# A change to a kernel

A Trainium2 kernel in raw Bass. Each change is traced through the code before it is run; then its result is given, and at the end why.

## The inputs

From the reference program:

~~~python
D_MODEL = 1024
BATCH = 1
SEQ = 512
DEPTH = 1
HEAD_DIM = 64
N_HEADS_NSA = 8
N_KV_NSA = 2
G_NSA = N_HEADS_NSA // N_KV_NSA
N_HEADS_SWA = 8
N_KV_SWA = 2
G_SWA = N_HEADS_SWA // N_KV_SWA
D_NSA = N_HEADS_NSA * HEAD_DIM
D_SWA = N_HEADS_SWA * HEAD_DIM
D_MIX = D_NSA + D_SWA
N_HEADS_TOTAL = N_HEADS_NSA + N_HEADS_SWA
KV_NSA = N_KV_NSA * HEAD_DIM
KV_SWA = N_KV_SWA * HEAD_DIM
N_NSA_BRANCHES = 3
IN_SPLITS = (D_NSA,) + (KV_NSA,) * (2 * N_NSA_BRANCHES) + (N_HEADS_NSA * N_NSA_BRANCHES, D_SWA, KV_SWA, KV_SWA)
N_IN = sum(IN_SPLITS)
CMP_LEN = 32
CMP_STRIDE = 16
CMP_HIDDEN = 256
SEL_LEN = 64
SEL_TOPK = 16
SEL_CHUNK = 64
NSA_WINDOW = 512
SWA_WINDOW = 128
BLOCK_Q = 128
N_EXPERTS = 16
N_GROUPS = 4
EXPERTS_PER_GROUP = N_EXPERTS // N_GROUPS
TOP_K = 2
D_EXPERT = 512
EPS = 1e-6
NEG_INF = -1e30
ATTN_SCALE = HEAD_DIM ** -0.5
kernel_name = 'hybrid_nsa_swa_sink_grouped_moe_adaln'
~~~

The reference program's inputs, by name, type and shape:

~~~text
x: float32 [1, 512, 1024]
c: float32 [1, 1024]
w_router: float32 [1024, 16]
ada_w: float32 [1, 1024, 6144]
ada_b: float32 [1, 6144]
norm1_g: float32 [1, 1024]
norm2_g: float32 [1, 1024]
w_in: float32 [1, 1024, 2072]
w_out: float32 [1, 1024, 1024]
nsa_q_gain: float32 [1, 64]
nsa_k_gain: float32 [1, 3, 64]
cmp_pos_k: float32 [1, 32, 64]
cmp_pos_v: float32 [1, 32, 64]
cmp_w1_k: float32 [1, 2048, 256]
cmp_w2_k: float32 [1, 256, 64]
cmp_w1_v: float32 [1, 2048, 256]
cmp_w2_v: float32 [1, 256, 64]
swa_q_gain: float32 [1, 64]
swa_k_gain: float32 [1, 64]
swa_sinks: float32 [1, 8]
beta_nsa: float32 [1, 512]
beta_swa: float32 [1, 512]
moe_w1: float32 [1, 16, 1024, 512]
moe_w3: float32 [1, 16, 1024, 512]
moe_w2: float32 [1, 16, 512, 1024]
~~~

## The kernel

This version passes the check below. Parts that the changes do not touch are left out, as marked.

~~~python
from contextlib import ExitStack
import concourse.bass as bass
from concourse import mybir
ALU = mybir.AluOpType
ACT = mybir.ActivationFunctionType
AX = mybir.AxisListType
F32 = mybir.dt.float32
BF16 = mybir.dt.bfloat16
I32 = mybir.dt.int32
U32 = mybir.dt.uint32
P = 128
T, D = 512, 1024
TT = T // P
KD = D // P
DH = 64
HN, HS, KV = 8, 8, 2
GQ = HN // KV
NK = 32
CMP_LEN, CMP_STRIDE, CMP_HID = 32, 16, 256
NC = (T - CMP_LEN) // CMP_STRIDE + 1
SWA_WINDOW = 128
NE, NG, EPG, DE = 16, 4, 4, 512
EPS = 1e-6
NEG = -1e30
ROUND = 2.0 ** 23
CHUNK = 4096
C_QN, C_KC, C_VC, C_KSL, C_VSL, C_KW, C_VW, C_GATE, C_QS, C_KS, C_VS = (
    0, 512, 640, 768, 896, 1024, 1152, 1280, 1304, 1816, 1944)
N_IN = 2072
KA = 5
W_GROUPS = [(0, 512), (512, 512), (1024, 280), (1304, 512), (1816, 256)]
R_QN, R_QS, R_KSL, R_KW, R_KS, N_R = 0, 8, 16, 18, 20, 22
NSA_UNITS = [[(3, 0, 0, 512, 0)], [(3, 1, 0, 512, 0)],
             [(0, 0, 0, 128, 0), (2, 0, 128, 384, 0)], [(0, 1, 0, 128, 0), (2, 1, 128, 384, 0)],
             [(1, 0, 0, 256, 0), (1, 1, 256, 256, 0)]]
SWA_UNITS = [[(0, 2, 0, 128, 0), (1, 2, 128, 256, 0)], [(2, 2, 0, 256, 128), (3, 2, 256, 256, 256)]]
NU, SU = len(NSA_UNITS), len(SWA_UNITS)
N_UNITS = GQ * (NU + SU)
SWA_SLOT = (0, 2, 3, 4)
BT = 32
NT = P // BT
HB, DN = DE // NT, D // NT
MIN_BLOCKS = 2
MAXB = (2 * T) // BT + MIN_BLOCKS * NE
N_ROWS = -(-(MAXB + 2) * BT // P) * P
def decoder_layer(nc, x, c, w_router, ada_w, ada_b, norm1_g, norm2_g, w_in, w_out, nsa_q_gain, nsa_k_gain,
# ... lines 47 to 51 left out
    with ctx:
        def sb(name, shape, dt=F32):
            return ctx.enter_context(nc.sbuf_tensor(name, shape, dt))
        def sem(name):
            return ctx.enter_context(nc.semaphore(name))
        x_sb = sb("x_sb", [P, TT, D])
        featT = sb("featT", [P, KD, T])
# ... lines 59 to 61 left out
        acc = pool_sb[:, 7 * CHUNK:8 * CHUNK].rearrange("p (b n) -> p b n", b=2)
# ... lines 63 to 68 left out
        vrow = sb("vrow", [40, P])
        vcol = sb("vcol", [P, 40])
# ... lines 71 to 75 left out
        ident = sb("ident", [P, P])
        ones = sb("ones", [P, P])
# ... lines 78 to 80 left out
        mod_col = sb("mod_col", [P, 4 * KD])
# ... lines 82 to 88 left out
        def view(at, *shape):
            n = 1
            for d in shape:
                n *= d
            v = att[:, at[0]:at[0] + n]
            at[0] += n
            if len(shape) == 2:
                v = v.rearrange("p (a b) -> p a b", a=shape[0])
            if len(shape) == 3:
                v = v.rearrange("p (a b c) -> p a b c", a=shape[0], b=shape[1])
            return v
        at = [0]
# ... lines 101 to 142 left out
        at = [5120]
# ... lines 144 to 162 left out
        xg = blkbuf[0:BT, 0:D]
# ... lines 164 to 171 left out
        xs = nc.dram_tensor("expert_rows", (N_ROWS, D), F32, kind="Internal").ap()
        wr = sb("wr", [P, KD, NE])
# ... lines 174 to 179 left out
        SLOT = (3, 0, 6)
        def chunk_of(slot, m, k):
            c = SLOT[slot] + m
            return pool_sb[:, c * CHUNK:(c + 1) * CHUNK].rearrange("p (k n) -> p k n", k=k)
        exp_w13 = [pool_sb[:, c * CHUNK:(c + 2) * CHUNK].rearrange("p (m k n) -> p m k n", m=2, k=KD) for c in SLOT]
        exp_w2 = [chunk_of(slot, 2, NT) for slot in range(3)]
        S2 = [ctx.enter_context(nc.psum_tensor(f"score{i}", [P, 2, 512], F32)) for i in range(2)]
        banks = [S2[0][:, 0, :], S2[0][:, 1, :], S2[1][:, 0, :], S2[1][:, 1, :]]
        banks += [ctx.enter_context(nc.psum_tensor(f"bank{i}", [P, 512], F32))[:, :] for i in range(4, 8)]
        s_small = sem("s_small")
# ... lines 190 to 217 left out
        n_o = sem("n_o")
        w_o = sem("w_o")
# ... lines 220 to 273 left out
        s_wr = sem("s_wr")
# ... lines 275 to 281 left out
        o_x = sem("o_x")
# ... lines 283 to 296 left out
        r_chain = sem("r_chain")
# ... lines 298 to 318 left out
        m_y = sem("m_y")
        m_ye = sem("m_ye")
        c_g = [sem(f"c_g{i}") for i in range(TT)]
        out_t = out[0].rearrange("(i p) d -> p i d", p=P)
        x_t = x[0].rearrange("(i p) d -> p i d", p=P)
        ada_t = ada_w[0].rearrange("(k p) n -> k p n", p=P)
        win_t = w_in[0].rearrange("(k p) n -> p k n", p=P)
        KSRC = [(C_KSL, R_KSL, 2), (C_KW, R_KW, 3), (C_KS, R_KS, 5)]
        V_COL = {0: C_VSL, 1: C_VW, 2: C_VS}
        def unit_of(u):
            if u < GQ * NU:
                return u // NU, u % NU, NSA_UNITS[u % NU]
            i, j = (u - GQ * NU) // SU, (u - GQ * NU) % SU
            return GQ + i, j, SWA_UNITS[j]
        def slope_of(t, b):
            return slopes_nsa[b * GQ + t] if t < GQ else slopes_swa[b * GQ + t - GQ]
        def slot_of(t):
            return t % 2 if t < GQ else SWA_SLOT[t - GQ]
        def width(segs):
            return segs[-1][2] + segs[-1][3]
        def sq_heads(at0, nh):
            return sqf[:, at0:at0 + TT * nh * DH].rearrange("p (i h d) -> p i h d", i=TT, h=nh)
        block = ctx.enter_context(nc.Block())
        N_ZERO = N_ROWS // P
        def blocks_of(eng, e):
            lo = eng.value_load(block_start[0:1, bass.ds(e, 1)], min_val=0, max_val=MAXB - MIN_BLOCKS)
            hi = eng.value_load(block_start[0:1, bass.ds(e + 1, 1)], min_val=MIN_BLOCKS, max_val=MAXB)
            return lo, hi
        def all_blocks(eng):
            return eng.value_load(block_start[0:1, NE:NE + 1], min_val=MIN_BLOCKS * NE, max_val=MAXB)
        def block_pairs(eng):
            return eng.value_load(block_start[0:1, NE + 1:NE + 2], min_val=MIN_BLOCKS * NE // 2, max_val=MAXB // 2)
        N_SMALL = 16 * (7 + 12)
        def ada1_slot(k, w):
            at = stage[:, k, 0:2 * w] if k < 3 else ring[:, 1, (k - 3) * 2 * KA * P:(k - 3) * 2 * KA * P + 2 * w]
            return at.rearrange("p (s n) -> p s n", s=2)
        def ada1_cols(part):
            return slice(0, KA * P) if part == 0 else slice(KA * P, D)
        X_BANK = (4, 5, 0, 1, 2, 6, 7, 6)
        def pj_bank(g, i):
            return banks[i] if g == 1 else banks[4 + i]
        @block.sync
        def _(sp):
            sp.dma_start(vrow[0:8, :], c.rearrange("a (r n) -> (a r) n", n=P)).then_inc(s_c, 16)
            sp.dma_start(vrow[8:16, :], norm1_g.rearrange("a (r n) -> (a r) n", n=P)).then_inc(s_c, 16)
            for i in range(TT):
                sp.dma_start(x_sb[:, i, :], x_t[:, i, :]).then_inc(s_x[i], 16)
            def load_ada1(part, k):
                cols = ada1_cols(part)
                src = ada_t[k, :, 0:2 * D].rearrange("p (s n) -> p s n", s=2)[:, :, cols]
                sp.dma_start(ada1_slot(k, cols.stop - cols.start), src).then_inc(s_ada1[k], 16)
            for k in range(KD):
                load_ada1(0, k)
            for g, (c0, w) in enumerate(W_GROUPS[:2]):
                sp.dma_start(w_stage[:, g, 0:KA, 0:w], win_t[:, 0:KA, c0:c0 + w]).then_inc(s_wa[g], 16)
            for b in range(2):
                half = slice(b * GQ * DH, (b + 1) * GQ * DH)
                sp.dma_start(vrow[24:28, b * DH:(b + 1) * DH], beta_nsa[0, half].rearrange("(i d) -> i d", d=DH)).then_inc(s_small, 16)
                sp.dma_start(vrow[28:32, b * DH:(b + 1) * DH], beta_swa[0, half].rearrange("(i d) -> i d", d=DH)).then_inc(s_small, 16)
            for n, pos in enumerate((cmp_pos_k, cmp_pos_v)):
                sp.dma_start(pos_row[:, n * P:(n + 1) * P], pos[0].rearrange("(l b) d -> l (b d)", b=2)).then_inc(s_small, 16)
            for k in range(KD):
                sp.wait_ge(s_ada_used, k + 1)
                load_ada1(1, k)
            for g, (c0, w) in enumerate(W_GROUPS[:3]):
                k0 = KA if g < 2 else 0
                sp.dma_start(w_stage[:, g, k0:KD, 0:w], win_t[:, k0:KD, c0:c0 + w]).then_inc(s_win[g], 16)
            def load_ada(n):
                g, k = n // KD, n % KD
                sp.wait_ge(s_ada_used, max(n + 6, KD + 3))
                sp.dma_start(stage[:, n % 3, :], ada_t[k, :, g * 2048:(g + 1) * 2048]).then_inc(s_ada_w[n % 3], 16)
            for n in range(KD, 3 * KD):
                load_ada(n)
            sp.wait_ge(s_pj, 5 * TT)
            for n, (w1, w2) in enumerate(((cmp_w1_k, cmp_w2_k), (cmp_w1_v, cmp_w2_v))):
                sp.dma_start(cmp_w1[:, n * CMP_LEN // 2:(n + 1) * CMP_LEN // 2, :], w1[0].rearrange("(l p) n -> p l n", p=P)).then_inc(s_cw, 16)
                sp.dma_start(cmp_w2[:, 2 * n:2 * n + 2, :], w2[0].rearrange("(b p) n -> p b n", p=P)).then_inc(s_cw, 16)
            sp.dma_start(wr[:], w_router.rearrange("(k p) n -> p k n", p=P)).then_inc(s_wr, 16)
            sp.wait_ge(t_zero, 1)
            for g in range(N_ZERO):
                sp.dma_start(xs[g * P:(g + 1) * P, :].rearrange("p (a n) -> p a n", n=2 * P),
                             zeros_f[:].unsqueeze(1).broadcast_to([P, D // (2 * P), 2 * P])).then_inc(s_rows, 16)
            sp.wait_ge(s_kcv, 1)
            for g in range(2):
                for b in range(2):
                    rows = w_out[0, g * 512 + b * 256:g * 512 + (b + 1) * 256, :]
                    sp.dma_start(w_out_sb[b * DH:(b + 1) * DH, 4 * g:4 * g + 4, :], rows.rearrange("(i d) n -> d i n", d=DH)).then_inc(s_wo, 16)
            MOE_W = (moe_w1, moe_w3, moe_w2)
            def load_matrix(e, m):
                done = e_w2[e % 3] if m == 2 else e_w13[e % 3]
                sp.dma_start(chunk_of(e % 3, m, DE // P if m == 2 else KD),
                             MOE_W[m][0, e].rearrange("(k p) n -> p k n", p=P)).then_inc(done, 16)
            load_matrix(1, 2)
            sp.wait_ge(a_pv, N_UNITS)
            for m in range(3):
                load_matrix(0, m)
            load_matrix(2, 1)
            sp.wait_ge(o_pj, 2 * TT)
            load_matrix(1, 0)
            load_matrix(1, 1)
            sp.wait_ge(o_x, 2 * TT)
# ... lines 420 to 430 left out
            for i in range(TT):
                sp.wait_ge(o_fin, i + 1)
                sp.dma_start(out_t[:, i, :], x_sb[:, i, :]).then_inc(s_out, 16)
            sp.wait_ge(s_out, 16 * TT)
        @block.scalar
        def _(act):
            def step(ins):
                step.n += 1
                ins.then_inc(s_act, 1)
                act.wait_ge(s_act, step.n)
            step.n = 0
            act.dma_start(vrow[16:24, :], norm2_g.rearrange("a (r n) -> (a r) n", n=P)).then_inc(s_small, 16)
            act.wait_ge(s_acc0, 1)
            act.dma_start(acc[0:1, 0, :], ada_b[0:1, 0:2048]).then_inc(s_ada_b0, 16)
            gains = [nsa_q_gain[0:1], nsa_k_gain[0, 0:1], nsa_k_gain[0, 1:2], nsa_k_gain[0, 2:3], swa_q_gain[0:1], swa_k_gain[0:1]]
            for n, g in enumerate(gains):
                for b in range(2):
                    act.dma_start(gain_row[n:n + 1, b * DH:(b + 1) * DH], g).then_inc(s_small, 16)
            act.wait_ge(s_cc, 1)
            nc.scalar.activation(cond_e[:], vcol[:, 0:8], ACT.Exp, scale=-1.0).then_inc(s_ce, 1)
            for i in range(TT):
                act.wait_ge(s_x[i], 16)
                nc.scalar.activation(norm_x[:, i, :], x_sb[:, i, :], ACT.Square, accum_out=ssq[:, i:i + 1]).then_inc(s_ssq, 1)
            act.wait_ge(s_rs, 1)
            for i in range(TT):
                nc.scalar.activation(norm_x[:, i, :], x_sb[:, i, :], ACT.Copy, scale=rstd[:, i:i + 1]).then_inc(s_nx, 1)
            act.dma_start(sinks[:], swa_sinks.broadcast_to([P, HS])).then_inc(s_sinks, 16)
            act.wait_ge(s_acc0, 2)
            act.dma_start(acc[0:1, 1, :], ada_b[0:1, 2048:4096]).then_inc(s_ada_b, 16)
            for k in range(KA, KD):
                act.wait_ge(s_tr, k - KA + 1 if k < KD - 1 else KD)
                nc.scalar.activation(featT[:, k, :], banks[X_BANK[k]], ACT.Copy).then_inc(s_raw, 1)
            def modulated(k, src):
                nc.scalar.activation(featT[:, k, :], src, ACT.Identity, scale=mod_col[:, k:k + 1],
                                     bias=mod_col[:, 8 + k:9 + k]).then_inc(s_u_a, 1)
            act.wait_ge(s_modc, 1)
            for k in range(1, KA, 2):
# ... lines 468 to 472 left out
            for g, (c0, n) in enumerate(W_GROUPS):
                for i in range(1, TT, 2):
                    act.wait_ge(s_pj, g * TT + i + 1)
                    nc.scalar.activation(proj[:, i, c0:c0 + n], pj_bank(g, i)[:, 0:n], ACT.Copy).then_inc(s_pje_a, 1)
                act.wait_ge(s_pje_v, 2 * (g + 1))
                act.wait_ge(s_pje_a, 2 * (g + 1))
# ... lines 479 to 487 left out
            act.wait_ge(s_cols, 1)
            nc.scalar.activation(gates[:], proj[:, :, C_GATE:C_GATE + 3 * HN], ACT.Exp, scale=-1.0).then_inc(s_gexp, 1)
            for n in range(4):
                act.wait_ge(s_zt, n + 1)
                nc.scalar.activation(zT[0:DH, n, :], banks[2 + n][0:DH, :], ACT.Copy)
                nc.scalar.activation(zT[DH:P, n, 0:T - 1], banks[2 + n][DH:P, 1:T], ACT.Copy).then_inc(s_zT, 1)
            for n in range(3):
                act.wait_ge(s_kt, n + 1)
                nc.scalar.activation(kT[:, n, :], banks[n % 2], ACT.Copy,
                                     scale=gain_col[:, KSRC[n][2]:KSRC[n][2] + 1]).then_inc(s_kT, 1)
            act.wait_ge(s_hid, 1)
            for n in range(2):
                nc.scalar.activation(hid[0:KV * NC, n * CMP_HID:(n + 1) * CMP_HID], banks[4 + n][0:KV * NC, 0:CMP_HID],
                                     ACT.Gelu_apprx_tanh).then_inc(s_gelu, 1)
            act.wait_ge(s_hidt, 1)
            nc.scalar.activation(hidT[:], banks[6][:, 0:4 * KV * NC], ACT.Copy).then_inc(s_hidT, 1)
            act.wait_ge(s_kcc, 1)
            for v in range(KV):
# ... lines 506 to 513 left out
            def queries_T(t):
                act.wait_ge(a_qt, t + 1)
                gain = 0 if t < GQ else 4
                Y = banks[6 + (t if t < GQ else GQ) % 2]
                nc.scalar.activation(qT[:, slot_of(t), :], Y, ACT.Copy, scale=gain_col[:, gain:gain + 1]).then_inc(a_qT, 1)
            def out_T(t):
                last = NU * (t + 1) if t < GQ else GQ * NU + SU * (t - GQ + 1)
                act.wait_ge(a_pv, last)
                O = banks[6 + t % 2]
                nc.scalar.activation(squares[:, t, :], O, ACT.Square)
                nc.scalar.activation(featT[:, t, :], O, ACT.Copy, scale=vcol[:, 24 + t:25 + t]).then_inc(n_o if t < GQ else w_o, 1)
            def exps(u):
                t, j, segs = unit_of(u)
                act.wait_ge(a_m, u + 1)
                for b in range(2):
                    for n, (q, r, off, w, k0) in enumerate(segs):
                        p = probs[:, u % 3, b, off:off + w]
                        m = nc.scalar.activation(p, p, ACT.Exp, scale=-1.0, bias=nmax[:, u % 3, b, n:n + 1],
                                                 accum_out=sums[:, u % 3, b, n:n + 1])
                if t >= GQ:
                    m = nc.scalar.activation(esink[:, u % 3], esink[:, u % 3], ACT.Exp)
                m.then_inc(a_p, 1)
            def evac(u):
                t, j, segs = unit_of(u)
                act.wait_ge(a_t, u + 1)
                if u >= 2:
                    act.wait_ge(a_pv, u - 1)
                nc.scalar.activation(probsT[:, u % 2, 0, 0:width(segs)], banks[4][:, 0:width(segs)], ACT.Copy).then_inc(a_ev_a, 1)
            def cmp_exp(t):
                act.wait_ge(c_m, t + 1)
                for b in range(2):
                    m = nc.scalar.activation(scm[:, :, b, :], scm[:, :, b, :], ACT.Exp, scale=slope_of(t, b))
                m.then_inc(c_e, 1)
            def cmp_T(t):
                act.wait_ge(c_t, t + 1)
                nc.scalar.activation(pcT[0:2 * NK, :], banks[6 + t % 2][0:2 * NK, :], ACT.Copy).then_inc(c_T, 1)
            queries_T(0)
            exps(0)
# ... lines 552 to 571 left out
            def scaled(j):
                act.wait_ge(o_pj, j + 1)
                if j >= 2:
                    act.wait_ge(o_x, j - 1)
                nc.scalar.activation(o_tmp[:, j % 2, :], banks[2 * (j % 2)], ACT.Copy, scale=orstd[:, j // 2:j // 2 + 1]).then_inc(o_a, 1)
            def squares2(j):
                act.wait_ge(o_x, j + 1)
                i, h = j // 2, j % 2
                nc.scalar.activation(junk2[:, 0:512], x_sb[:, i, h * 512:(h + 1) * 512], ACT.Square,
                                     accum_out=ssq2h[:, h, i:i + 1]).then_inc(r_sq, 1)
                act.wait_ge(r_sq, j + 1)
            def x2_T(j):
                act.wait_ge(r_tr, j + 1)
                i = j // 2
                nc.scalar.activation(featT[:, 0:4, i * P:(i + 1) * P], banks[4].rearrange("p (k t) -> p k t", k=4), ACT.Copy).then_inc(r_ev_a, 1)
            def x_hat(i):
                act.wait_ge(r_rs, i + 1)
                nc.scalar.activation(norm_x[:, i, :], x_sb[:, i, :], ACT.Copy, scale=rstd2[:, i:i + 1]).then_inc(r_xh, 1)
            for j in range(2 * TT):
                scaled(j)
# ... lines 592 to 602 left out
            def xg_load(g):
                act.dma_start(xg_in, xs[bass.ds(g * BT, BT), :]).then_inc(s_xg, 16)
            def block_of_rows(g):
                act.wait_ge(m_h1, g + 1)
                nc.scalar.activation(silu, banks[0][:, 0:HB], ACT.Silu).then_inc(m_si, 1)
                act.wait_ge(m_cp, g + 3)
                xg_load(g + 3)
# ... lines 610 to 621 left out
        def _(pool):
# ... lines 623 to 692 left out
            def store_rows(y, g, n):
                pool.wait_ge(m_ye, g + 2)
                pool.dma_start(xs[bass.ds(g * BT, BT), :].rearrange("r (h n) -> h r n", h=NT), y).then_inc(s_ys[n], 16)
            with pool.Fori(0, pairs - 1) as m:
                for n in range(2):
# ... lines 698 to 709 left out
        def _(dve):
            def step(ins):
                step.n += 1
                ins.then_inc(s_dve, 1)
                dve.wait_ge(s_dve, step.n)
            step.n = 0
            dve.wait_ge(s_ct, 1)
            nc.vector.tensor_copy(vcol[:, 0:16], banks[7][:, 0:16]).then_inc(s_cc, 1)
            dve.wait_ge(s_ce, 1)
            step(nc.vector.tensor_scalar(cond_e[:], cond_e[:], 1.0, None, ALU.add))
# ... lines 720 to 722 left out
            def ada1(part, k):
                dve.wait_ge(s_ada1[k], 16 * (part + 1))
                if part == 0 and k == 0:
                    dve.wait_ge(s_ada_b0, 16)
                if part + k > 0:
                    dve.wait_ge(s_ada_used, KD * part + k)
                cols = ada1_cols(part)
                a = acc[:, 0, :].rearrange("p (s n) -> p s n", s=2)[:, :, cols]
                nc.vector.scalar_tensor_tensor(out=a, in0=ada1_slot(k, cols.stop - cols.start), scalar=cond[:, k:k + 1],
                                               in1=a, op0=ALU.mult, op1=ALU.add).then_inc(s_ada_used, 1)
            def mod1_columns(k0, k1):
                n = k1 - k0
                nc.vector.scalar_tensor_tensor(out=mod_col[:, k0:k1], in0=banks[3][:, 2 * k0 + n:2 * k1], scalar=1.0, in1=vcol[:, 8 + k0:8 + k1],
                                               op0=ALU.add, op1=ALU.mult)
                nc.vector.tensor_copy(mod_col[:, 8 + k0:8 + k1], banks[3][:, 2 * k0:2 * k0 + n]).then_inc(s_modc, 1)
            for k in range(KD):
                ada1(0, k)
# ... lines 740 to 750 left out
                ada1(1, k)
            dve.wait_ge(s_mod, 2)
            mod1_columns(KA, KD)
            dve.wait_ge(s_modc, 2)
            dve.wait_ge(s_raw, KD - KA)
            for k in range(KA, KD, 2):
                nc.vector.tensor_scalar(featT[:, k, :], featT[:, k, :], mod_col[:, k:k + 1], mod_col[:, 8 + k:9 + k],
                                        ALU.mult, ALU.add).then_inc(s_u_v, 1)
            dve.wait_ge(s_small_t, 1)
            nc.vector.tensor_copy(vcol[:, 16:32], banks[3][:, 48:64])
            nc.vector.tensor_copy(gain_col[:], banks[3][:, 64:70])
            nc.vector.tensor_copy(pos_col[:], banks[3][:, 96:96 + CMP_LEN]).then_inc(s_cols, 1)
            def ada(n):
                g, k = n // KD, n % KD
                dve.wait_ge(s_ada_w[n % 3], 16 * ((n - KD - (n - 2) % 3) // 3 + 1))
                if k == 0:
                    if g < 2:
                        dve.wait_ge(s_ada_b, 16)
                    else:
                        dve.wait_ge(s_ada_b2, 16)
                dve.wait_ge(s_ada_used, n + KD)
                nc.vector.scalar_tensor_tensor(out=acc[:, g % 2, :], in0=stage[:, n % 3, :], scalar=cond[:, k:k + 1],
                                               in1=acc[:, g % 2, :], op0=ALU.mult, op1=ALU.add).then_inc(s_ada_used, 1)
            n = KD
            for g, (c0, w) in enumerate(W_GROUPS):
                for i in range(0, TT, 2):
# ... lines 777 to 782 left out
                    for _ in range(2):
                        if n < 3 * KD:
                            ada(n)
                            n += 1
                            if n == 2 * KD:
                                dve.wait_ge(s_mod, 3)
                                nc.vector.tensor_copy(gate1_row[:, 0:512], banks[0][:])
                                nc.vector.tensor_copy(gate1_row[:, 512:1024], banks[1][:])
                                nc.vector.tensor_copy(mod_col[:, 24:32], banks[2][:, 0:8]).then_inc(s_modc, 1)
                            if n == 3 * KD:
                                dve.wait_ge(s_mod, 4)
                                for h in range(NT):
                                    at0 = (h * DN) % 512
                                    nc.vector.tensor_copy(gate2_part[h * BT:(h + 1) * BT, :],
                                                          banks[h * DN // 512][h * BT:(h + 1) * BT, at0:at0 + DN])
                                nc.vector.scalar_tensor_tensor(
                                    out=mod_col[:, 16:24], in0=banks[2][:, 0:8], scalar=1.0, in1=vcol[:, 16:24],
                                    op0=ALU.add, op1=ALU.mult).then_inc(s_modc, 1)
            dve.wait_ge(s_sq, 5)
            nc.vector.tensor_reduce(hstat[:, :, R_KS:R_KS + 2], sq_heads(1024, 2), AX.X, ALU.add).then_inc(s_hred, 1)
            dve.wait_ge(s_hred, 5)
            nc.vector.tensor_scalar(hrstd[:], hstat[:], 1.0 / DH, EPS, ALU.mult, ALU.add).then_inc(s_hms, 1)
            dve.wait_ge(s_gexp, 1)
            step(nc.vector.tensor_scalar(gates[:], gates[:], 1.0, None, ALU.add))
            step(nc.vector.reciprocal(gates[:], gates[:]))
            g4 = gates[:].rearrange("p i (h b) -> p i h b", b=3)
            step(nc.vector.tensor_tensor(g4[:, :, :, 0], g4[:, :, :, 0], rowok[:].unsqueeze(2).broadcast_to([P, TT, HN]), ALU.mult))
            dve.wait_ge(s_hrs, 1)
            for n, (c0, r0, _) in enumerate(KSRC):
                nc.vector.tensor_tensor(khat[:, n, :, :].rearrange("p i (v d) -> p i v d", v=KV),
                                        proj[:, :, c0:c0 + KV * DH].rearrange("p i (v d) -> p i v d", v=KV),
                                        hrstd[:, :, r0:r0 + KV].unsqueeze(3).broadcast_to([P, TT, KV, DH]), ALU.mult).then_inc(s_khat, 1)
            dve.wait_ge(s_zT, 4)
            for n in range(4):
# ... lines 817 to 832 left out
            dve.wait_ge(s_kcsq, 2)
            nc.vector.tensor_scalar(kcss[0:NC, 0:2], kcss[0:NC, 0:2], 1.0 / DH, EPS, ALU.mult, ALU.add).then_inc(s_kcms, 1)
            dve.wait_ge(s_kcrs, 1)
            dve.wait_ge(s_kcc, 1)
# ... lines 837 to 839 left out
            def chain(ins, sem, base):
                chain.n += 1
                ins.then_inc(sem, 1)
                dve.wait_ge(sem, base + chain.n)
            chain.n = 0
            def ac(ins):
                chain(ins, a_chain, 0)
# ... lines 847 to 852 left out
            def queries(t):
                c0, r0 = (C_QN, R_QN) if t < GQ else (C_QS, R_QS)
                g = t % GQ
                if t >= 2:
                    dve.wait_ge(a_qt, t - 1)
                q = proj[:, :, c0:c0 + HN * DH].rearrange("p i (b g d) -> p i b g d", b=2, g=GQ)[:, :, :, g, :]
                rs = hrstd[:, :, r0:r0 + HN].rearrange("p i (b g) -> p i b g", b=2)[:, :, :, g]
                nc.vector.tensor_tensor(qhat[t % 2].rearrange("p i (b d) -> p i b d", b=2), q,
                                        rs.unsqueeze(3).broadcast_to([P, TT, 2, DH]), ALU.mult).then_inc(a_q, 1)
            def masked(u):
                t, j, segs = unit_of(u)
# ... lines 864 to 902 left out
            def evac(u):
                t, j, segs = unit_of(u)
                dve.wait_ge(a_t, u + 1)
                if u >= 2:
                    dve.wait_ge(a_pv, u - 1)
                nc.vector.tensor_copy(probsT[:, u % 2, 1, 0:width(segs)], banks[5][:, 0:width(segs)]).then_inc(a_ev_v, 1)
            def cmp_masked(t):
                dve.wait_ge(c_s, t + 1)
                if t > 0:
                    dve.wait_ge(c_t, t)
                Y = banks[6 + t % 2][:, 0:TT * 2 * NK].rearrange("p (i b n) -> p i b n", i=TT, b=2)
                ac(nc.vector.tensor_tensor(scm, Y, strip_c.unsqueeze(2).broadcast_to([P, TT, 2, NK]), ALU.add))
                ac(nc.vector.tensor_reduce(cmax[:], scm, AX.X, ALU.max, negate=True))
                nc.vector.tensor_tensor(scm, scm, cmax[:].unsqueeze(3).broadcast_to([P, TT, 2, NK]), ALU.add).then_inc(c_m, 1)
            def cmp_weights(t):
                dve.wait_ge(c_e, t + 1)
                ac(nc.vector.tensor_reduce(cfac[:], scm, AX.X, ALU.add))
                ac(nc.vector.reciprocal(cfac[:], cfac[:]))
                g = gates[:].rearrange("p i (b g c) -> p i b g c", b=2, g=GQ)[:, :, :, t, 0]
                ac(nc.vector.tensor_tensor(cfac[:], cfac[:], g, ALU.mult))
                nc.vector.tensor_tensor(scm, scm, cfac[:].unsqueeze(3).broadcast_to([P, TT, 2, NK]), ALU.mult).then_inc(c_w, 1)
            def add_squares(n):
                if n < GQ:
                    dve.wait_ge(n_o, n + 1)
                else:
                    dve.wait_ge(w_o, n - GQ + 1)
                first = n // GQ * GQ
                add_squares.n += 1
                nc.vector.tensor_tensor(squares[:, first, :], squares[:, first, :], squares[:, n, :], ALU.add).then_inc(o_sq, 1)
                dve.wait_ge(o_sq, add_squares.n)
# ... lines 933 to 973 left out
            def residual1(j):
                i, h = j // 2, slice((j % 2) * 512, (j % 2 + 1) * 512)
                dve.wait_ge(o_a, j + 1)
                t = o_tmp[:, j % 2, :]
                chain(nc.vector.scalar_tensor_tensor(out=t, in0=banks[2 * (j % 2) + 1], scalar=orstd[:, TT + i:TT + i + 1], in1=t,
                                                     op0=ALU.mult, op1=ALU.add), r_chain, 0)
                chain(nc.vector.tensor_tensor(t, t, gate1_row[:, h], ALU.mult), r_chain, 0)
                nc.vector.tensor_tensor(x_sb[:, i, h], x_sb[:, i, h], t, ALU.add).then_inc(o_x, 1)
            def mean_square(i):
                dve.wait_ge(r_sq, 2 * i + 2)
                chain(nc.vector.tensor_tensor(ssq2[:, i:i + 1], ssq2h[:, 0, i:i + 1], ssq2h[:, 1, i:i + 1], ALU.add), r_chain, 0)
                nc.vector.tensor_scalar(rstd2[:, i:i + 1], ssq2[:, i:i + 1], 1.0 / D, EPS, ALU.mult, ALU.add).then_inc(r_ms, 1)
            def x2_T(j):
                dve.wait_ge(r_tr, j + 1)
                i = j // 2
                nc.vector.tensor_copy(featT[:, 4:8, i * P:(i + 1) * P], banks[5].rearrange("p (k t) -> p k t", k=4)).then_inc(r_ev_v, 1)
            def logits_T(i):
                dve.wait_ge(r_lt, i + 2)
                if i > 0:
                    dve.wait_ge(r_lg, i)
                nc.vector.tensor_copy(lgT[:], banks[6][:, i * P:(i + 1) * P]).then_inc(r_ltc, 1)
            def logits(i):
                dve.wait_ge(r_lg, i + 1)
                dve.wait_ge(r_rs, i + 1)
                if i == 0:
                    dve.wait_ge(r_ltc, 1)
                nc.vector.scalar_tensor_tensor(out=aff[:, i, :], in0=banks[7][:, i * NE:(i + 1) * NE], scalar=rstd2[:, i:i + 1], in1=bias_row[:],
                                               op0=ALU.mult, op1=ALU.add).then_inc(r_aff, 1)
# ... lines 1002 to 1018 left out
            def ch(ins):
                chain(ins, r_chain, 0)
            def g4(v):
                return v.rearrange("p i (g e) -> p (i g) e", e=EPG)
            def flat(v):
                return v.rearrange("p i g -> p (i g)")
            def over(v, n):
                return v.unsqueeze(2).broadcast_to([P, v.shape[1], n])
# ... lines 1027 to 1034 left out
            def first_max(onehot, scores, best, work, count):
                ch(nc.vector.tensor_reduce(best, scores, AX.X, ALU.max))
                ch(nc.vector.tensor_tensor(work, scores, over(best, EPG), ALU.is_equal))
                ch(nc.vector.tensor_tensor(work, work, descend.unsqueeze(1).broadcast_to([P, count, EPG]), ALU.mult))
                ch(nc.vector.tensor_reduce(flat(cmax4)[:, 0:count], work, AX.X, ALU.max))
                ch(nc.vector.tensor_tensor(onehot, work, over(flat(cmax4)[:, 0:count], EPG), ALU.is_equal))
# ... lines 1041 to 1076 left out
            def rows_in(g):
                dve.wait_ge(s_xg, g * 16 + 16)
                if not (isinstance(g, int) and g == 0):
                    dve.wait_ge(m_xt, g)
                nc.vector.tensor_copy(xg, xg_in).then_inc(m_cp, 1)
            def xg_T(g):
                dve.wait_ge(m_xt, g + 1)
                nc.vector.tensor_tensor(xgT, banks[4][:, 0:KD * BT].rearrange("p (k r) -> p k r", k=KD),
                                        mod_col[:, 16:24].unsqueeze(2).broadcast_to([P, KD, BT]), ALU.mult).then_inc(m_sc, 1)
                dve.wait_ge(m_sc, g + 1)
                nc.vector.tensor_tensor(xgT, xgT, mod_col[:, 24:32].unsqueeze(2).broadcast_to([P, KD, BT]), ALU.add).then_inc(m_xv, 1)
            def hmid_T(g):
                dve.wait_ge(m_h, g + 1)
                nc.vector.transpose(hT, hmid).then_inc(m_hT, 1)
            def rows_out(y):
                nc.vector.tensor_tensor(y, banks[2][:, 0:DN], gate2_part[:], ALU.mult).then_inc(m_ye, 1)
            def hidden(g):
                dve.wait_ge(m_si, g + 1)
                if not (isinstance(g, int) and g == 0):
                    dve.wait_ge(m_hT, g)
                nc.vector.tensor_tensor(hmid, silu, banks[0][:, HB:2 * HB], ALU.mult).then_inc(m_h, 1)
                xg_T(g + 1)
            def block_of_rows(g, y):
                hidden(g)
                dve.wait_ge(m_y, g)
                hmid_T(g)
                rows_out(y)
                rows_in(g + 2)
# ... lines 1105 to 1131 left out
            for i in range(TT):
# ... lines 1133 to 1135 left out
                nc.vector.scalar_tensor_tensor(out=x_sb[:, i, :], in0=yab[:, 1, i, :], scalar=wab[:, TT + i:TT + i + 1],
                                               in1=x_sb[:, i, :], op0=ALU.mult, op1=ALU.add).then_inc(o_fin, 1)
        @block.tensor
        def _(pe):
            pe.wait_ge(s_const, 1)
            pe.wait_ge(s_c, 32)
            nc.tensor.transpose(banks[7][:, 0:16], vrow[0:16, :], ident[0:16, 0:16]).then_inc(s_ct, 1)
            pe.wait_ge(s_cc, 1)
            def x_transposes(k):
                if k == KD - 1:
                    pe.wait_ge(s_raw, 1)
                pe.wait_ge(s_nx, TT)
                for i in range(TT):
                    m = nc.tensor.transpose(banks[X_BANK[k]][:, i * P:(i + 1) * P], norm_x[:, i, k * P:(k + 1) * P], ident[:])
                m.then_inc(s_tr, 1)
            for k in (KA, KA + 1, *range(KA), KD - 1):
                x_transposes(k)
            def mod1(k0, k1):
                n = k1 - k0
                for j in range(2 * n):
                    at0 = (j // n) * D + (k0 + j % n) * P
                    m = nc.tensor.matmul(banks[3][:, 2 * k0 + j:2 * k0 + j + 1], acc[:, 0, at0:at0 + P], ones[:, 0:1], start=True, stop=True)
                m.then_inc(s_mod, 1)
            def project(g, i, k0, k1):
                c0, n = W_GROUPS[g]
                for k in range(k0, k1):
                    if g == 0 and i == 0 and k < KA:
                        pe.wait_ge(s_u_a if k % 2 else s_u_v, k // 2 + 1)
                    m = nc.tensor.matmul(pj_bank(g, i)[:, 0:n], featT[:, k, i * P:(i + 1) * P], w_stage[:, g % 3, k, 0:n],
                                         start=(k == 0), stop=(k == KD - 1))
                return m
            pe.wait_ge(s_ada_used, KD)
            mod1(0, KA)
            for g in range(2):
                pe.wait_ge(s_wa[g], 16)
                for i in range(TT - g):
                    if g == 0 and i == 2:
                        pe.wait_ge(s_raw, KD - KA)
                    project(g, i, 0, KA)
            pe.wait_ge(s_small, N_SMALL)
            nc.tensor.transpose(banks[3][:, 32:64], vrow[0:32, :], ident[0:32, 0:32])
            nc.tensor.transpose(banks[3][:, 64:70], gain_row[:, :], ident[0:6, 0:6])
            for n in range(2):
                h = CMP_LEN // 2
                m = nc.tensor.transpose(banks[3][:, 96 + n * h:96 + (n + 1) * h], pos_row[:, n * P:(n + 1) * P], ident[0:h, 0:h])
            m.then_inc(s_small_t, 1)
            pe.wait_ge(s_ada_used, 2 * KD)
            mod1(KA, KD)
            pe.wait_ge(s_u_v, 5)
            pe.wait_ge(s_u_a, 3)
# ... lines 1186 to 1192 left out
            for g in range(2, len(W_GROUPS)):
# ... lines 1194 to 1197 left out
                if g in (2, 4):
                    b = 1 if g == 2 else 0
                    pe.wait_ge(s_ada_used, 24 if g == 2 else 32)
                    if g == 2:
                        pe.wait_ge(s_pje_v, 4)
                        pe.wait_ge(s_pje_a, 4)
                    if g == 4:
                        pe.wait_ge(s_modc, 3)
                    row, col = (0, 1024) if g == 2 else (1024, 0)
                    for h in range(2):
                        nc.tensor.matmul(banks[h][:], ones[:], acc[:, b, row + h * 512:row + (h + 1) * 512], start=True, stop=True)
                    for k in range(8):
                        m = nc.tensor.matmul(banks[2][:, k:k + 1], acc[:, b, col + k * P:col + (k + 1) * P], ones[:, 0:1],
                                             start=True, stop=True)
                    m.then_inc(s_mod, 1)
            pe.wait_ge(s_modc, 4)
            pe.wait_ge(s_pje_v, 10)
            pe.wait_ge(s_pje_a, 10)
            for n in range(4):
                for i in range(TT):
                    z = proj[:, i, C_KC + n * DH:C_KC + (n + 1) * DH]
                    nc.tensor.matmul(banks[2 + n][0:DH, i * P:(i + 1) * P], z, ident[:], start=True, stop=True)
# ... lines 1220 to 1249 left out
            pe.wait_ge(s_kchat, 1)
            nc.tensor.transpose(banks[6][:, 0:NC], kchat[0:NC, :], ident[0:NC, 0:NC]).then_inc(s_kct, 1)
            pe.wait_ge(s_kcT, 1)
            def queries_T(t):
                pe.wait_ge(a_q, t + 1)
                Y = banks[6 + (t if t < GQ else GQ) % 2]
                if t > GQ:
                    pe.wait_ge(a_qT, t)
                if GQ >= t >= 2:
                    pe.wait_ge(n_o, t - 1)
                for i in range(TT):
                    m = nc.tensor.transpose(Y[:, i * P:(i + 1) * P], qhat[t % 2][:, i, :], ident[:])
                m.then_inc(a_qt, 1)
            def scores(u):
                t, j, segs = unit_of(u)
                if j == 0:
                    pe.wait_ge(a_qT, t + 1)
                if u >= 2:
                    pe.wait_ge(a_m, u - 1)
                for q, r, off, w, k0 in segs:
                    for b in range(2):
                        half = slice(b * DH, (b + 1) * DH)
                        m = nc.tensor.matmul(banks[2 * (u % 2) + b][:, off:off + w], qT[half, slot_of(t), q * P:(q + 1) * P],
                                             kT[half, r, k0:k0 + w], start=True, stop=True)
                m.then_inc(a_s, 1)
            def weighed_T(u):
                t, j, segs = unit_of(u)
                pe.wait_ge(a_d, u + 1)
                if u >= 1:
                    pe.wait_ge(a_ev_a, u)
                    pe.wait_ge(a_ev_v, u)
                for q, r, off, w, k0 in segs:
                    for at0 in range(off, off + w, P):
                        for b in range(2):
                            m = nc.tensor.transpose(banks[4 + b][:, at0:at0 + P], probs[:, u % 3, b, at0:at0 + P], ident[:])
                m.then_inc(a_t, 1)
            def values(u):
                t, j, segs = unit_of(u)
                O = banks[6 + t % 2]
                if j == 0:
                    if t >= 2:
                        pe.wait_ge(n_o, min(t - 1, GQ))
                    if t > GQ + 1:
                        pe.wait_ge(w_o, t - GQ - 1)
# ... lines 1294 to 1310 left out
            def cmp_scores(t):
                pe.wait_ge(a_qT, t + 1)
                for i in range(TT):
                    m = nc.tensor.matmul(banks[6 + t % 2][:, i * 2 * NK:(i + 1) * 2 * NK], qT[:, slot_of(t), i * P:(i + 1) * P], kcBD,
                                         start=True, stop=True)
                m.then_inc(c_s, 1)
            def cmp_T(t):
                pe.wait_ge(c_w, t + 1)
                for i in range(TT):
                    m = nc.tensor.matmul(banks[6 + t % 2][0:2 * NK, i * P:(i + 1) * P], scm[:, i, :, :].rearrange("p b n -> p (b n)"),
                                         ident[:], start=True, stop=True)
                m.then_inc(c_t, 1)
# ... lines 1323 to 1346 left out
            pe.wait_ge(a_m, N_UNITS)
            pe.wait_ge(n_o, GQ)
            def half_project(j, g):
                i, h = j // 2, slice((j % 2) * 512, (j % 2 + 1) * 512)
                for k in range(4):
                    m = nc.tensor.matmul(banks[2 * (j % 2) + g], featT[:, 4 * g + k, i * P:(i + 1) * P], w_out_sb[:, 4 * g + k, h],
                                         start=(k == 0), stop=(k == 3))
                return m
            def out_project(j):
                pe.wait_ge(o_x, j - 1)
                half_project(j, 0)
                half_project(j, 1).then_inc(o_pj, 1)
            half_project(0, 0)
            half_project(1, 0)
            pe.wait_ge(o_sq, 6)
            pe.wait_ge(w_o, GQ)
            for g in range(2):
                for i in range(TT):
                    m = nc.tensor.matmul(banks[7][:, g * TT + i:g * TT + i + 1], squares[:, 4 * g, i * P:(i + 1) * P], ones[:, 0:1],
                                         start=True, stop=True)
            m.then_inc(o_ssq, 1)
            pe.wait_ge(w_o, GQ)
            for j in range(2):
                half_project(j, 1).then_inc(o_pj, 1)
            pe.wait_ge(r_wr, 1)
            for k in range(KD):
                m = nc.tensor.matmul(banks[6][:, 0:NE], ones[:], wr_shifted[:, k, :], start=(k == 0), stop=(k == KD - 1))
            m.then_inc(r_lt, 1)
            def x2_T(j):
                pe.wait_ge(o_x, j + 1)
                if j >= 2:
                    pe.wait_ge(r_ev_v if j % 2 else r_ev_a, j // 2)
                i, h = j // 2, j % 2
                for k in range(4):
                    m = nc.tensor.transpose(banks[4 + h][:, k * P:(k + 1) * P], x_sb[:, i, (4 * h + k) * P:(4 * h + k + 1) * P], ident[:])
                m.then_inc(r_tr, 1)
            def logits_T(j):
                i, h = j // 2, j % 2
                pe.wait_ge(r_ev_v if h else r_ev_a, i + 1)
                if h == 0:
                    pe.wait_ge(r_ltc, i + 1)
                for q in range(NT):
                    m = nc.tensor.matmul(banks[6][q * BT:(q + 1) * BT, i * P:(i + 1) * P], wr_scaled[:, 4 * h + q, :],
                                         featT[:, 4 * h + q, i * P:(i + 1) * P], start=(h == 0), stop=(h == 1))
                if h:
                    m.then_inc(r_lt, 1)
            def logits(i):
                pe.wait_ge(r_ltc, i + 2)
                if i == 0:
                    pe.wait_ge(o_ms, 1)
                else:
                    pe.wait_ge(r_aff, i)
                nc.tensor.matmul(banks[7][:, i * NE:(i + 1) * NE], lgT[:], fold[:], start=True, stop=True).then_inc(r_lg, 1)
# ... lines 1400 to 1420 left out
                o = slice(i * NE, (i + 1) * NE)
                for j in range(i):
                    m = nc.tensor.matmul(banks[1][:, o], ones_b[:], mcount[:, j * NE:(j + 1) * NE], start=(j == 0),
                                         stop=(i == TT and j == TT - 1))
                if i < TT:
                    m = nc.tensor.matmul(banks[1][:, o], tri_b[:], mcount[:, o], start=(i == 0), stop=True)
            m.then_inc(r_rank, 1)
            def xg_T():
                for k in range(KD):
                    m = nc.tensor.transpose(banks[4][:, k * BT:(k + 1) * BT], xg[:, k * P:(k + 1) * P], ident[0:BT, 0:BT])
                m.then_inc(m_xt, 1)
            def inner(slot, g):
                pe.wait_ge(m_xv, g + 1)
                for k in range(KD):
                    w = exp_w13[slot][:, :, k, :].rearrange("p m (c h a) -> p m c h a", h=NT, a=BT)
                    if k == KD - 1:
                        pe.wait_ge(m_cp, g + 2)
                    for h in range(NT):
                        mm = nc.tensor.matmul(banks[0][h * BT:(h + 1) * BT, 0:2 * HB], xgT[:, k, :], w[:, :, :, h, :],
                                              start=(k == 0), stop=(k == KD - 1))
                mm.then_inc(m_h1, 1)
            def outer(g, slot):
                pe.wait_ge(m_hT, g + 1)
                pe.wait_ge(m_ye, g + 1)
                for c in range(NT):
                    for h in range(NT):
                        mm = nc.tensor.matmul(banks[2][h * BT:(h + 1) * BT, 0:DN], hT[:, c * BT:(c + 1) * BT],
                                              exp_w2[slot][:, c, h * DN:(h + 1) * DN], start=(c == 0), stop=(c == NT - 1))
                mm.then_inc(m_y, 1)
            def stage_of(g, slot, slot_before, uses):
                pe.wait_ge(e_w13[slot], uses * 32)
                pe.wait_ge(m_h, g)
                inner(slot, g)
                xg_T()
                pe.wait_ge(e_w2[slot], uses * 16)
                outer(g - 1, slot_before)
            def expert(e, slot, uses):
                lo, hi = blocks_of(pe, e)
                stage_of(lo, slot, (slot + 2) % 3, uses)
                with pe.Fori(lo + 1, hi) as g:
                    stage_of(g, slot, slot, uses)
# ... lines 1462 to 1473 left out
_INS = ['x', 'c', 'w_router', 'ada_w', 'ada_b', 'norm1_g', 'norm2_g', 'w_in', 'w_out', 'nsa_q_gain', 'nsa_k_gain',
        'cmp_pos_k', 'cmp_pos_v', 'cmp_w1_k', 'cmp_w2_k', 'cmp_w1_v', 'cmp_w2_v', 'swa_q_gain', 'swa_k_gain',
        'swa_sinks', 'beta_nsa', 'beta_swa', 'moe_w1', 'moe_w3', 'moe_w2']
def kernel(**inputs):
# ... lines 1478 to 1483 left out
    for name in _INS:
        a = _np.ascontiguousarray(inputs[name])
        arrays[f"in_{name}"] = a
        args.append(nc.dram_tensor(f"in_{name}", a.shape, _mybir.dt.from_np(a.dtype), kind="ExternalInput").ap())
    args.append(nc.dram_tensor("out_dram", (1, T, D), F32, kind="ExternalOutput").ap())
# ... lines 1489 to 1492 left out
~~~

## The check

Each version is built for the chip and then run in the instruction-level simulator with its race detector on. The run must end, and the outputs must be finite and agree with the reference within bounds. A version can fail by a data race, a semaphore race, a deadlock, NaN or inf, wrong values, a read of memory that it has not written, or a refusal by the build. The simulator fills memory that was never written with NaN and refuses most reads of bytes that still belong to an earlier tile.

## Change 1, to the kernel above

~~~diff
--- before.py
+++ after.py
@@ -325,6 +325,9 @@
         win_t = w_in[0].rearrange("(k p) n -> p k n", p=P)
         KSRC = [(C_KSL, R_KSL, 2), (C_KW, R_KW, 3), (C_KS, R_KS, 5)]
         V_COL = {0: C_VSL, 1: C_VW, 2: C_VS}
+        def strided(k):
+            at = k // NT * (D // 2) + k % NT
+            return slice(at, (k // NT + 1) * (D // 2), NT)
         def unit_of(u):
             if u < GQ * NU:
                 return u // NU, u % NU, NSA_UNITS[u % NU]
@@ -373,8 +376,8 @@
                 sp.dma_start(w_stage[:, g, 0:KA, 0:w], win_t[:, 0:KA, c0:c0 + w]).then_inc(s_wa[g], 16)
             for b in range(2):
                 half = slice(b * GQ * DH, (b + 1) * GQ * DH)
-                sp.dma_start(vrow[24:28, b * DH:(b + 1) * DH], beta_nsa[0, half].rearrange("(i d) -> i d", d=DH)).then_inc(s_small, 16)
-                sp.dma_start(vrow[28:32, b * DH:(b + 1) * DH], beta_swa[0, half].rearrange("(i d) -> i d", d=DH)).then_inc(s_small, 16)
+                sp.dma_start(vrow[16:20, b * DH:(b + 1) * DH], beta_nsa[0, half].rearrange("(i d) -> i d", d=DH)).then_inc(s_small, 16)
+                sp.dma_start(vrow[20:24, b * DH:(b + 1) * DH], beta_swa[0, half].rearrange("(i d) -> i d", d=DH)).then_inc(s_small, 16)
             for n, pos in enumerate((cmp_pos_k, cmp_pos_v)):
                 sp.dma_start(pos_row[:, n * P:(n + 1) * P], pos[0].rearrange("(l b) d -> l (b d)", b=2)).then_inc(s_small, 16)
             for k in range(KD):
@@ -393,7 +396,7 @@
             for n, (w1, w2) in enumerate(((cmp_w1_k, cmp_w2_k), (cmp_w1_v, cmp_w2_v))):
                 sp.dma_start(cmp_w1[:, n * CMP_LEN // 2:(n + 1) * CMP_LEN // 2, :], w1[0].rearrange("(l p) n -> p l n", p=P)).then_inc(s_cw, 16)
                 sp.dma_start(cmp_w2[:, 2 * n:2 * n + 2, :], w2[0].rearrange("(b p) n -> p b n", p=P)).then_inc(s_cw, 16)
-            sp.dma_start(wr[:], w_router.rearrange("(k p) n -> p k n", p=P)).then_inc(s_wr, 16)
+            sp.dma_start(wr[:].rearrange("p (h k) n -> p h k n", h=2), w_router.rearrange("(h p k) n -> p h k n", h=2, k=NT)).then_inc(s_wr, 16)
             sp.wait_ge(t_zero, 1)
             for g in range(N_ZERO):
                 sp.dma_start(xs[g * P:(g + 1) * P, :].rearrange("p (a n) -> p a n", n=2 * P),
@@ -406,8 +409,11 @@
             MOE_W = (moe_w1, moe_w3, moe_w2)
             def load_matrix(e, m):
                 done = e_w2[e % 3] if m == 2 else e_w13[e % 3]
-                sp.dma_start(chunk_of(e % 3, m, DE // P if m == 2 else KD),
-                             MOE_W[m][0, e].rearrange("(k p) n -> p k n", p=P)).then_inc(done, 16)
+                if m == 2:
+                    sp.dma_start(chunk_of(e % 3, m, NT), MOE_W[m][0, e].rearrange("(k p) n -> p k n", p=P)).then_inc(done, 16)
+                else:
+                    sp.dma_start(chunk_of(e % 3, m, KD).rearrange("p (h k) n -> p h k n", h=2),
+                                 MOE_W[m][0, e].rearrange("(h p k) n -> p h k n", h=2, k=NT)).then_inc(done, 16)
             load_matrix(1, 2)
             sp.wait_ge(a_pv, N_UNITS)
             for m in range(3):
@@ -439,7 +445,7 @@
                 ins.then_inc(s_act, 1)
                 act.wait_ge(s_act, step.n)
             step.n = 0
-            act.dma_start(vrow[16:24, :], norm2_g.rearrange("a (r n) -> (a r) n", n=P)).then_inc(s_small, 16)
+            act.dma_start(vcol[:, 24:32].rearrange("p (h k) -> p h k", h=2), norm2_g[0].rearrange("(h p k) -> p h k", h=2, k=NT)).then_inc(s_small, 16)
             act.wait_ge(s_acc0, 1)
             act.dma_start(acc[0:1, 0, :], ada_b[0:1, 0:2048]).then_inc(s_ada_b0, 16)
             gains = [nsa_q_gain[0:1], nsa_k_gain[0, 0:1], nsa_k_gain[0, 1:2], nsa_k_gain[0, 2:3], swa_q_gain[0:1], swa_k_gain[0:1]]
@@ -521,7 +527,7 @@
                 act.wait_ge(a_pv, last)
                 O = banks[6 + t % 2]
                 nc.scalar.activation(squares[:, t, :], O, ACT.Square)
-                nc.scalar.activation(featT[:, t, :], O, ACT.Copy, scale=vcol[:, 24 + t:25 + t]).then_inc(n_o if t < GQ else w_o, 1)
+                nc.scalar.activation(featT[:, t, :], O, ACT.Copy, scale=vcol[:, 16 + t:17 + t]).then_inc(n_o if t < GQ else w_o, 1)
             def exps(u):
                 t, j, segs = unit_of(u)
                 act.wait_ge(a_m, u + 1)
@@ -757,7 +763,7 @@
                 nc.vector.tensor_scalar(featT[:, k, :], featT[:, k, :], mod_col[:, k:k + 1], mod_col[:, 8 + k:9 + k],
                                         ALU.mult, ALU.add).then_inc(s_u_v, 1)
             dve.wait_ge(s_small_t, 1)
-            nc.vector.tensor_copy(vcol[:, 16:32], banks[3][:, 48:64])
+            nc.vector.tensor_copy(vcol[:, 16:24], banks[3][:, 48:56])
             nc.vector.tensor_copy(gain_col[:], banks[3][:, 64:70])
             nc.vector.tensor_copy(pos_col[:], banks[3][:, 96:96 + CMP_LEN]).then_inc(s_cols, 1)
             def ada(n):
@@ -796,7 +802,7 @@
                                     nc.vector.tensor_copy(gate2_part[h * BT:(h + 1) * BT, :],
                                                           banks[h * DN // 512][h * BT:(h + 1) * BT, at0:at0 + DN])
                                 nc.vector.scalar_tensor_tensor(
-                                    out=mod_col[:, 16:24], in0=banks[2][:, 0:8], scalar=1.0, in1=vcol[:, 16:24],
+                                    out=mod_col[:, 16:24], in0=banks[2][:, 0:8], scalar=1.0, in1=vcol[:, 24:32],
                                     op0=ALU.add, op1=ALU.mult).then_inc(s_modc, 1)
             dve.wait_ge(s_sq, 5)
             nc.vector.tensor_reduce(hstat[:, :, R_KS:R_KS + 2], sq_heads(1024, 2), AX.X, ALU.add).then_inc(s_hred, 1)
@@ -1173,7 +1179,7 @@
                         pe.wait_ge(s_raw, KD - KA)
                     project(g, i, 0, KA)
             pe.wait_ge(s_small, N_SMALL)
-            nc.tensor.transpose(banks[3][:, 32:64], vrow[0:32, :], ident[0:32, 0:32])
+            nc.tensor.transpose(banks[3][:, 32:56], vrow[0:24, :], ident[0:24, 0:24])
             nc.tensor.transpose(banks[3][:, 64:70], gain_row[:, :], ident[0:6, 0:6])
             for n in range(2):
                 h = CMP_LEN // 2
@@ -1207,7 +1213,7 @@
                     for h in range(2):
                         nc.tensor.matmul(banks[h][:], ones[:], acc[:, b, row + h * 512:row + (h + 1) * 512], start=True, stop=True)
                     for k in range(8):
-                        m = nc.tensor.matmul(banks[2][:, k:k + 1], acc[:, b, col + k * P:col + (k + 1) * P], ones[:, 0:1],
+                        m = nc.tensor.matmul(banks[2][:, k:k + 1], acc[:, b, col:col + D][:, strided(k)], ones[:, 0:1],
                                              start=True, stop=True)
                     m.then_inc(s_mod, 1)
             pe.wait_ge(s_modc, 4)
@@ -1378,7 +1384,7 @@
                     pe.wait_ge(r_ev_v if j % 2 else r_ev_a, j // 2)
                 i, h = j // 2, j % 2
                 for k in range(4):
-                    m = nc.tensor.transpose(banks[4 + h][:, k * P:(k + 1) * P], x_sb[:, i, (4 * h + k) * P:(4 * h + k + 1) * P], ident[:])
+                    m = nc.tensor.transpose(banks[4 + h][:, k * P:(k + 1) * P], x_sb[:, i, strided(4 * h + k)], ident[:])
                 m.then_inc(r_tr, 1)
             def logits_T(j):
                 i, h = j // 2, j % 2
@@ -1427,7 +1433,7 @@
             m.then_inc(r_rank, 1)
             def xg_T():
                 for k in range(KD):
-                    m = nc.tensor.transpose(banks[4][:, k * BT:(k + 1) * BT], xg[:, k * P:(k + 1) * P], ident[0:BT, 0:BT])
+                    m = nc.tensor.transpose(banks[4][:, k * BT:(k + 1) * BT], xg[:, strided(k)], ident[0:BT, 0:BT])
                 m.then_inc(m_xt, 1)
             def inner(slot, g):
                 pe.wait_ge(m_xv, g + 1)
~~~

### Trace

1. The hunks in order.
- `strided(k)`: a new slice helper, step NT = 4.
- Beta loads: `vrow[24:28]`, `vrow[28:32]` become `vrow[16:20]`, `vrow[20:24]`, still on `s_small`.
- `wr` load: DRAM view `(k p) n` becomes `(h p k) n`, on `s_wr`.
- `load_matrix`: for m of 0 and 1 the rows are read as `(h p k)`; m = 2 keeps `(k p)`. Semaphore `done` as before.
- `norm2_g`: DMA straight into `vcol[:, 24:32]` instead of `vrow[16:24]`, on `s_small`.
- `out_T` scale: `vcol[:, 24 + t]` becomes `vcol[:, 16 + t]`.
- VectorE copy: `vcol[:, 16:32]` shrinks to `vcol[:, 16:24]` from `banks[3][:, 48:56]`.
- `mod_col[:, 16:24]`: `in1` becomes `vcol[:, 24:32]`.
- PE transpose: 24 rows into `banks[3][:, 32:56]`.
- PE modulation columns, `x2_T` and `xg_T`: source columns become `strided(...)`.

2. Is `strided` the right size and inside bounds? For k = 0: at = 0, slice(0, 512, 4), elements 0, 4, ..., 508, so 128. For k = 3: slice(3, 512, 4) ends at 511, 128 elements. For k = 4: at = 512, slice(512, 1024, 4). For k = 7: at = 515, slice(515, 1024, 4), ends at 1023, 128 elements. A floor of (512 - 3) / 4 would be 127, but numpy-like slicing takes the ceiling, so the shape is 128. The eight slices cover 0..1023 once each. Slot k, partition p holds feature (k // 4) * 512 + 4p + k % 4.

3. Do the DRAM views give the same order? `"(h p k) n -> p h k n", h=2, k=NT` leaves p = 1024 / 8 = 128, and the row is h*512 + p*4 + k. The destination groups the KD axis as `(h k)`, so slot 4h + k. This equals step 2's mapping for `wr`, and for w1 and w3 through `chunk_of(e % 3, m, KD)`. For w2 the contracted axis is the expert's hidden axis, 512 = 4 * 128, which no transpose here has permuted; it stays `(k p)`. That matches `hT` and `exp_w2[slot][:, c, ...]`, neither touched.

4. Are the new DMAs legal? For a w1 load the destination takes partitions from dim 0, and h, k, n are element steps inside the partition. Per partition there are two source runs of 4 * 512 floats. The slowest dim is 128 on both sides. For `norm2_g[0]`, a 1-D row of 1024 (the old rearrange shows the leading axis is `a`), the runs are 4 floats, with the last dim contiguous. Descriptor counts are a few dozen per engine, far under the 65,535 that the Trainium skill gives for HWDGE.

5. Does every factor that meets a permuted operand use the same permutation? The shift columns come at g = 2 with b = 1, col = 1024: for k = 5, `acc[:, 1, 1024:2048][:, strided(5)]` starts at element 513 of that half, step 4. The scale columns come at g = 4 with b = 0, col = 0. Output partition p of column k is then feature (k // 4) * 512 + 4p + k % 4. `norm2_g` in `vcol[:, 24:32]` has h, k, p in the same order, so `(1 + scale) * norm2` multiplies like with like. The first `row` halves, the gates, are still taken contiguously and are applied to output columns, which nothing permutes. Consistent.

6. Router path: `x2_T(j)` puts `strided(4 * h + k)` into `banks[4 + h]` block k; both evacuations carry block k to `featT` slot 4h + k; `logits_T` contracts `wr_scaled[:, 4 * h + q, :]` with that slot. The lines that form `wr_scaled` and `wr_shifted` are left out; both are named from `wr`, and `wr` and `mod_col` share one order, so a slot-by-slot product stays right.

7. Does `x2_T` now read columns not yet written? It waits `o_x >= j + 1`, and `residual1(j)` writes only half j % 2 of row tile j // 2. For j = 0, h = 0: `strided(0..3)` spans 0..511. For j = 1, h = 1: `strided(4..7)` spans 512..1023. For j = 7 the same with i = 3. A plain stride of 8 over all 1024 would have crossed into the other half; `k // NT * (D // 2)` keeps the read inside the half the wait covers.

8. Expert path: `xg_T` reads all of `xg`'s 1024 columns across its eight transposes, as before. `m_xt` still follows the last, so the overwrite by `rows_in` is ordered unchanged. Slot k meets `mod_col[:, 16:24]` column k and `exp_w13[slot][:, :, k, :]`. Agreed with steps 3 and 5.

9. `vrow` and its transpose. Rows 0..7 are c, 8..15 norm1, 16..19 beta_nsa, 20..23 beta_swa, two halves each. All 24 rows are written before `pe.wait_ge(s_small, N_SMALL)` and `s_c` passes. The output starts at column 32, so rows 16..23 land at 48..55, which is the range VectorE copies. `vcol[:, 16 + t]`: t = 0 is beta_nsa row 0, t = 3 column 19, t = 4 column 20 = beta_swa row 0, t = 7 column 23. The old 24 + t mapped the same way. Both transpose operands have 24 partitions.

10. `s_small` count: beta 4, pos 2, norm2 1, gains 12, so 19 * 16 = 304 = `N_SMALL`. The only printed wait on it is for the full total.

11. Who orders the DMA write of `vcol[:, 24:32]` before its reader? The DMA increments `s_small`; PE waits for all 304, then its in-order transposes end in `s_small_t`; VectorE waits `s_small_t >= 1` before any `ada`, and the read of `vcol[:, 24:32]` comes after n = 24. Ordered. Other printed writers of `vcol` cover 0:16 and 16:24, disjoint bytes. A left-out initial write to `vcol` cannot be excluded from the print. ACT reads 16:24 after `s_cols`, which still follows the narrowed copy by queue order and completion of the later increment.

12. Strided operands on TensorE: the stationary `acc` slice and the transpose inputs step 4 elements along the free dim, within one partition, with dim 0 untouched. The Trainium skill describes SBUF operands as start plus step and count pairs, so a step of 4 fits. It costs cacheline locality, not correctness. PSUM outputs stay contiguous in the same banks, so zero regions and collisions do not move.

13. Weighing. Every permuted contraction uses one bijection on both sides, and no wait or count moved. The riskiest new access is the DMA into `vcol[:, 24:32]`, closed by `dve.wait_ge(s_small_t, 1)` behind PE's `N_SMALL` wait; next is `x2_T`, closed by the half split in `strided`. Residual risk lies in unseen uses of `vcol` and in the builder's stepped slices. The forecast is a pass.

Verdict before the run: it passes the check (chance of passing: 88 in 100).

### Result

The version passed the check. It also gave the right result on a Trainium2 chip.

## Why change 1 passed

A near version failed with a data race:

~~~text
RaceCondition: Single-core race (core 0)
WRITE(x_sb) without proper synchronization with prior op READ(x_sb) which is PE instruction #963, but this WRITE is only synchronized with PE instructions through #954.
Prior Instruction I-3475 :  PE Matmult wait:S[o_x]>=1 out=[dt.float32@bank4_set:[[512, 128], [1, 128]]] in=[dt.float32@ident_set:[[128, 128], [1, 128]], dt.float32@x_sb_set:[[4096, 128], [8, 128]]] start_tensor_calc=True stop_tensor_calc=True is_transpose=True tile_size=(128, 128) tile_position=(0, 0) 
[cut]
~~~

From that version to this one (the hunks that bear on the fault; 5 others are left out):

~~~diff
--- before.py
+++ after.py
@@ -326,4 +326,7 @@
         KSRC = [(C_KSL, R_KSL, 2), (C_KW, R_KW, 3), (C_KS, R_KS, 5)]
         V_COL = {0: C_VSL, 1: C_VW, 2: C_VS}
+        def strided(k):
+            at = k // NT * (D // 2) + k % NT
+            return slice(at, (k // NT + 1) * (D // 2), NT)
         def unit_of(u):
             if u < GQ * NU:
@@ -1379,5 +1385,5 @@
                 i, h = j // 2, j % 2
                 for k in range(4):
-                    m = nc.tensor.transpose(banks[4 + h][:, k * P:(k + 1) * P], x_sb[:, i, 4 * h + k:D:KD], ident[:])
+                    m = nc.tensor.transpose(banks[4 + h][:, k * P:(k + 1) * P], x_sb[:, i, strided(4 * h + k)], ident[:])
                 m.then_inc(r_tr, 1)
             def logits_T(j):
~~~

The easiest place to break is `x2_T`, which reads `x_sb` while VectorE is still adding the residual. PE runs `pe.wait_ge(o_x, j + 1)`, and `residual1(j)` writes only the half `(j % 2) * 512` to `(j % 2 + 1) * 512` of row tile `j // 2`. So at j = 0 only columns 0 to 511 of tile 0 are finished.

`strided(4 * h + k)` keeps the read there. For h = 0 its four slices, step 4, cover 0 to 511; for h = 1 they cover 512 to 1023, after o_x reaches 2.

The near version read `4 * h + k:D:KD`: 128 elements at step 8 across the whole row. The message shows that read: a transpose into bank4 waiting `S[o_x]>=1`, with `[8, 128]` on `x_sb`. Its columns from 512 up belong to `residual1(1)`, likely the reported WRITE, which is synchronized only with PE through #954, while the read is #963. By the code, such a read could also take columns before the residual was added; no run shows those values.

The rule comes from the code, and the message confirms it: a count on `o_x` covers one half per increment. The other operands on that contraction had to follow the same order, and the `(h p k)` views of `wr`, w1, w3 and `norm2_g` and the other `strided` reads do.

The trace in hindsight. The forecast was right. Step 7 decided it: it set the half written by `residual1` against the span read, and named the stride of 8 that would cross, as the near version's message then showed.

Step 5 has one slip: "The first `row` halves, the gates" holds only at g = 2; at g = 4 `row` is 1024, the second half. The conclusion stands, since both gate rows are read contiguously.

Step 13 ranked the `vcol[:, 24:32]` DMA above `x2_T`; the near version failed at the latter.

Step 6 rested on left-out lines forming `wr_scaled` and `wr_shifted`, and step 11 left an unseen write to `vcol` open. The simulator pass and the right chip result settle these for this version, along with the builder's stepped slices.

To carry over. When a change gives a read a new stride or column order, list the columns it spans and check that the semaphore count it waits for covers every one of them, then check that every operand of the same contraction uses the same order.
